# A change to a kernel

A Trainium2 kernel in raw Bass. Each change is traced through the code before it is run; then its result is given, and at the end why.

## The inputs

From the reference program:

~~~python
D_MODEL = 1024
BATCH = 1
SEQ = 1024
DEPTH = 1
CHUNK = 64
Q_BLOCK = 128
PLE_DIM = 256
D_FF = 4 * D_MODEL
EPS = 1e-6
GLA_HEADS = 4
GLA_DK = D_MODEL // 16
GLA_DV = D_MODEL // 8
GLA_GATE_RANK = 16
GLA_TAU = 16.0
GLA_WIDTH = GLA_HEADS * GLA_DV
MLA_HEADS = 8
MLA_NOPE = 64
MLA_ROPE = 32
MLA_V = 64
MLA_QK = MLA_NOPE + MLA_ROPE
MLA_Q_RANK = 256
MLA_KV_RANK = 128
MLA_WIDTH = MLA_HEADS * MLA_V
ROPE_THETA = 10000.0
D_MIX = GLA_WIDTH + MLA_WIDTH
IN_SPLITS = (GLA_HEADS * GLA_DK, GLA_HEADS * GLA_DK, GLA_WIDTH, GLA_GATE_RANK,
             GLA_WIDTH, MLA_Q_RANK, MLA_KV_RANK, MLA_ROPE)
D_IN = (GLA_HEADS * GLA_DK * 2 + GLA_WIDTH * 2 + GLA_GATE_RANK
        + MLA_Q_RANK + MLA_KV_RANK + MLA_ROPE)
POOL_WINDOWS = (2, 4, 8, 16)
N_POOL_GROUPS = len(POOL_WINDOWS)
POOL_WIDTH = D_MODEL // 2
POOL_GC = POOL_WIDTH // N_POOL_GROUPS
HEAD_DIM = 64
N_Q_HEADS = (D_MODEL // 2) // HEAD_DIM
N_KV_HEADS = 2
GROUP = N_Q_HEADS // N_KV_HEADS
WINDOW = 128
BLOCK = 128
def setup_inputs(seed=0):
    out = dict(first_inputs(seed))
    for name, value in second_inputs(seed + 1).items():
        if name != "x":
            out[name + "_2"] = value
    return out
def setup_inputs(seed=0):
    import zlib
    import numpy as np
    out = dict(_drawn_inputs(seed))
    spreads = {}
    factors = {'gla_gate_b': 2.89,
     'mla_q_norm': 6.879,
     'mla_kv_norm': 3.632,
     'qk_norm_q': 6.492,
     'qk_norm_k': 6.408,
     'ple_norm': 14.731,
     'b_ple_gate': 14.937,
     'b_in_2': 4.556,
     'attn_sinks_2': 8.0,
     'gla_gate_w2': 3.274,
     'gla_out_norm': 3.25}
    for name, (base, spread) in spreads.items():
        noise = np.random.default_rng([zlib.crc32(name.encode()), seed]).standard_normal(out[name].shape)
        drawn = base * np.exp(spread * noise) if base else spread * noise
        out[name] = __import__('jax').numpy.asarray(drawn.astype(out[name].dtype))
    for name, factor in factors.items():
        out[name] = (out[name] * factor).astype(out[name].dtype)
    return out
~~~

## The kernel

This version passes the check below. Parts that the changes do not touch are left out, as marked.

~~~python
import math
from contextlib import ExitStack
import concourse.bass as bass
import numpy as np
from concourse import mybir
F32 = mybir.dt.float32
F32R = mybir.dt.float32r
I32 = mybir.dt.int32
ACT = mybir.ActivationFunctionType
ALU = mybir.AluOpType
AX_X = mybir.AxisListType.X
P = 128
S = 1024
D = 1024
DT = D // P
HALF = 512
WIN = S // P
EPS = 1e-6
CHUNK = 64
GH, GDK, GDV, GRANK = 4, 64, 128, 16
NCH = S // CHUNK
MH, NOPE, ROPE, QKD = 8, 64, 32, 96
LEVELS = [32, 16, 8, 4, 2, 1]
PIECES = [(qt, c0, min((qt + 1) * P - c0, HALF)) for qt in range(WIN) for c0 in range(0, (qt + 1) * P, HALF)]
PIECES_T = [(half, kt, max(half * HALF, kt * P), (half + 1) * HALF - max(half * HALF, kt * P))
            for half in range(2) for kt in range(4 * half + 4)]
HD, NQ, NKV = 64, 8, 2
POOL_W = (2, 4, 8, 16)
NEG = -1e30
B_PP, B_WIN, B_WOUT, B_MLP1 = 0, 2, 18, 26
# ... lines 31 to 36 left out
def build(nc, t):
    ctx = ExitStack()
    with ctx:
        base = (nc.sbuf_base + 31) // 32 * 32
        nc.bump_sbuf(int(207.75 * 1024) + base - nc.sbuf_base)
        def at(name, shape, kb, dt=F32):
            return nc.alloc_sbuf_tensor_at(name, shape, dt, offset=base + int(kb * 1024))
        def sem(name):
            return ctx.enter_context(nc.semaphore(name))
        XB, PB, QB_, WB, TB, RB, CB = 0, 32, 96, 160, 184, 192, 204
        X = at("X", [P, DT, S], XB)
        opP_hi, opP_lo = at("opP_hi", [P, DT, S], PB, F32R), at("opP_lo", [P, DT, S], PB + 32, F32R)
        opQ_hi, opQ_lo = at("opQ_hi", [P, DT, S], QB_, F32R), at("opQ_lo", [P, DT, S], QB_ + 32, F32R)
        w_stage = at("w_stage", [P, 2, 1024], WB)
        w_hi, w_lo = at("w_hi", [P, 2, 1024], WB + 8, F32R), at("w_lo", [P, 2, 1024], WB + 16, F32R)
        T = at("T", [P, 2, S], TB)
# ... lines 53 to 56 left out
        ident = at("ident", [P, P], CB + 0.5)
        col = at("col", [P, NCOL], CB + 1)
        small = at("small", [P, 64], CB + 1.5)
        eps_c, one_c, halfpi_c = small[:, 0:1], small[:, 1:2], small[:, 2:3]
        p_hi, p_lo = at("p_hi", [P, 2, S], QB_, F32R), at("p_lo", [P, 2, S], QB_ + 8, F32R)
        p_f = at("p_f", [P, 2, S], QB_ + 16)
        ppout = at("ppout", [P, DT, S], QB_ + 32)
        Z = at("Z", [P, 16, S], QB_)
# ... lines 65 to 71 stand in the diff
        lmask = at("lmask", [P, len(LEVELS), CHUNK], RB + 9.5, I32)
        SC = at("SC", [P, 2, 2, WIN, P], PB)
        ST8 = at("ST8", [P, 2, NCH, P], PB + 16)
        KDT = at("KDT", [P, WIN, 256], PB + 32)
        QX = at("QX", [P, 2, S], PB + 40)
        SQG = at("SQG", [P, 2, S], PB + 48)
        decay = small[:, 8:40]
        head_root = [KE[h // 2][:, h % 2, :] for h in range(GH)]
        head_gate = [E[:, 0, :], E[:, 1, :], Bc[:, 0, :], Bc[:, 1, :]]
        LSQ = at("LSQ", [P, 3, S], XB)
        LRT = at("LRT", [P, 2, S], XB + 16)
        QK = at("QK", [P, 2, 2, S], XB)
        SQ = at("SQ", [P, 2, S], XB + 16)
        SW = at("SW", [P, 2, S], XB + 24)
        RR = at("RR", [P, 2, S], PB)
        CT, SN = at("CT", [P, S], PB + 8), at("SN", [P, S], PB + 12)
        PT = at("PT", [P, 4, HALF], PB + 32)
        VA = at("VA", [P, 2, WIN, P], PB + 40)
# ... lines 90 to 93 left out
        mrow = at("mrow", [P, P], QB_ + 20.5)
        pos_i = at("pos_i", [P, S], XB + 28, I32)
        ang, kf, ki = at("ang", [P, S], PB + 56), at("kf", [P, S], PB + 60), at("ki", [P, S], XB + 24, I32)
        mx8 = small[:, 40:48]
        mxb = small[:, 48:52]
        Z2 = at("Z2", [P, 10, S], QB_)
        tabC, tabS = at("tabC", [P, S], QB_ + 40), at("tabS", [P, S], QB_ + 44)
        swq = at("swq", [P, 4, S], XB + 16)
# ... lines 102 to 112 stand in the diff
        icnt = at("icnt", [P, 4, 16], CB + 1.75)
        m8, e8, d8, r8 = (small[:, 48 + 0:56], small[:, 56:64], small[:, 8:16], small[:, 16:24])
        nm8 = small[:, 24:32]
        Xre = at("Xre", [P, DT, S], PB + 32)
        ps = ctx.enter_context(nc.psum_tensor("ps", [P, 8, HALF], F32))
        def banks(a, n):
            return ps[:, a:a + n, :].rearrange("p a b -> p (a b)")
        w_landed = [sem("w_landed0"), sem("w_landed1")]
        w_hi_done, w_lo_done = sem("w_hi_done"), sem("w_lo_done")
        mm_done, evac_done = sem("mm_done"), sem("evac_done")
        operand_hi, operand_ready = sem("operand_hi"), sem("operand_ready")
        sq_done, ssq_done, stat_done, r_done = sem("sq_done"), sem("ssq_done"), sem("stat_done"), sem("r_done")
        x_landed = [sem(f"x_landed{k}") for k in range(DT)]
        x_back = [sem("x_back0"), sem("x_back1")]
        p_landed, cst_landed, ones_set = sem("p_landed"), sem("cst_landed"), sem("ones_set")
        pp_mm, pp_evac, pp_spilled = sem("pp_mm"), sem("pp_evac"), sem("pp_spilled")
        act_step, dve_step, pool_step = sem("act_step"), sem("dve_step"), sem("pool_step")
        relu_sq = sem("relu_sq")
# ... lines 131 to 143 stand in the diff
            return ap.to_broadcast(shape)
        class Link:
            def __init__(self, eng, steps):
                self.eng, self.steps, self.n = eng, steps, 0
            def __call__(self, ins):
                ins.then_inc(self.steps, 1)
                self.n += 1
                self.eng.wait_ge(self.steps, self.n)
        def tile(ap, n):
            return ap[:, n, :] if isinstance(n, int) else ap[:, bass.ds(n, 1), :].rearrange("p a b -> p (a b)")
# ... lines 154 to 168 left out
        def _(sp):
            def load(b, turn, n, slot):
                if not (isinstance(b, int) and b < 2):
                    sp.wait_ge(w_lo_done, b - 1)
                sp.dma_start(w_stage[:, slot, :], t["w_stream"][bass.ds(b * P, P), :]).then_inc(w_landed[slot], 16)
# ... lines 174 to 176 left out
            sp.wait_ge(evac_done, B_WOUT)
            def head_weights(h, slot):
                if not isinstance(h, int) or h >= 2:
                    sp.wait_ge(m["job"], h * 12 - 20)
                sp.dma_start(wq_h[:, slot, :], t["w_uq"][bass.ds(h * P, P), :]).then_inc(m[f"w{slot}"], 16)
                sp.dma_start(wk_h[:, slot, :], t["w_uk"][bass.ds(h * P, P), :]).then_inc(m[f"w{slot}"], 16)
            def swap(h, slot):
                sp.wait_ge(m["nrm"], h * 2 + 2)
                if not isinstance(h, int) or h >= 1:
                    sp.wait_ge(m["rope"], h)
                sp.dma_start(SW[64:80, :, :], QK[80:96, slot, :, :]).then_inc(m["swap"], 16)
                sp.dma_start(SW[80:96, :, :], QK[64:80, slot, :, :]).then_inc(m["swap"], 16)
# ... lines 189 to 198 left out
            def residual(k, turn, slot):
                if not isinstance(k, int):
                    sp.wait_ge(x_back[slot], turn * 16)
                sp.dma_start(tile(X, k), t["xT"][bass.ds(k * P, P), :]).then_inc(x_back[slot], 16)
# ... lines 203 to 210 left out
        def _(pool):
            link = Link(pool, pool_step)
            pool.dma_start(col[:, :], t["cols"]).then_inc(cst_landed, 16)
            pool.dma_start(ident[:, :], t["ident"]).then_inc(cst_landed, 16)
# ... lines 215 to 219 left out
            pool.memset(one_c, 1.0).then_inc(ones_set, 1)
            pool.memset(halfpi_c, math.pi / 2).then_inc(ones_set, 1)
            pool.wait_ge(pp_evac, 8)
            pool.dma_start(t["pp_spill"].rearrange("(k p) n -> p k n", p=P), ppout[:, :, :]).then_inc(pp_spilled, 16)
            pool.wait_ge(ssq_done, 9)
            pool.dma_start(gw2[0:GRANK, :], t["gw2"]).then_inc(g["w2"], 16)
            pool.dma_start(lmask[:, :, :], t["lmask"]).then_inc(g["consts"], 16)
            pool.dma_start(dmask[:, :], t["dmask"]).then_inc(g["consts"], 16)
# ... lines 228 to 233 stand in the diff
            pool.wait_ge(g["gated"], GH)
            pool.dma_start(pos_i[64:96, :], t["positions"].partition_broadcast(ROPE)).then_inc(m["misc"], 16)
            pool.wait_ge(g["fin"], GH)
            pool.memset(QK[96:97, :, 1, :], -1.0).then_inc(m["consts"], 1)
            pool.wait_ge(m["consts"], 1)
            pool.memset(VA[:, 0, :, 64:128], 1.0).then_inc(m["consts"], 1)
            pool.wait_ge(m["consts"], 2)
            pool.memset(VA[:, 1, :, 0:64], 1.0).then_inc(m["consts"], 1)
            pool.wait_ge(m["consts"], 3)
            pool.memset(mrow[0:1, 0:64], 0.0).then_inc(m["consts"], 1)
            pool.wait_ge(m["consts"], 4)
            pool.memset(mrow[0:1, 64:128], NEG).then_inc(m["consts"], 1)
            pool.wait_ge(m["sin"], 2)
            with pool.Fori(0, MH) as h:
                pool.wait_ge(m["swap"], h * 32 + 32)
                pool.tensor_tensor(SW[64:96, :, :], SW[64:96, :, :], bc(SN[64:96, :].unsqueeze(1), [ROPE, 2, S]), ALU.mult)\
                    .then_inc(m["swn"], 1)
# ... lines 251 to 253 left out
            with pool.Fori(1, DT) as i:
                pool.wait_ge(pp_used, i)
                pool.wait_ge(pp_spilled, 16)
                pool.dma_start(T[:, 1, :], t["pp_spill"][bass.ds(i * P, P), :]).then_inc(pp_back, 16)
            pool.wait_ge(x_upd, DT)
            pool.dma_start(t["x_spill"].rearrange("(k p) n -> p k n", p=P), X[:, :, :]).then_inc(s["spill"], 16)
            pool.wait_ge(mm_done, B_WIN2)
            pool.dma_start(tabC[:, :], t["tabC"]).then_inc(s["consts"], 16)
            pool.dma_start(tabS[:, :], t["tabS"]).then_inc(s["consts"], 16)
            pool.dma_start(icnt[:, :, :], t["icnt"]).then_inc(s["consts"], 16)
            pool.wait_ge(r_done, 4)
            pool.dma_start(wpool[:, :, :], t["w_pool"]).then_inc(s["consts"], 16)
            pool.wait_ge(s["spill"], 16)
            pool.memset(kpad[:, 0:P], 0.0).then_inc(s["zero"], 1)
            pool.memset(vpad[:, 0, :], 0.0).then_inc(s["zero"], 1)
            pool.memset(swk[:, :], 0.0).then_inc(s["zero"], 1)
            pool.memset(swq[:, :, :], 0.0).then_inc(s["zero"], 1)
            pool.wait_ge(s["zero"], 4)
            for z, sw, tiles in ((8, swq[:, :, :], slice(4, 8)), (9, swk[:, :].unsqueeze(1), slice(8, 9))):
                pool.wait_ge(s["z"], z)
                for a in (0, 64):
                    for u, v in ((a, a + 8), (a + 8, a)):
                        pool.dma_start(sw[u:u + 8], Z2[v:v + 8, tiles, :]).then_inc(s["swap"], 16)
            pool.wait_ge(s["swap"], 128)
            pool.wait_ge(s["consts"], 64)
            for sw, n in ((swq[:, :, :], 4), (swk[:, :].unsqueeze(1), 1)):
                pool.tensor_tensor(sw, sw, bc(tabS[:, :].unsqueeze(1), [P, n, S]), ALU.mult).then_inc(s["swn"], 1)
            pool.wait_ge(s["pool"], 4)
            pool.dma_start(mask2[:, :, :], t["mask2"]).then_inc(s["consts"], 16)
            pool.wait_ge(mm_done, B_WO2)
# ... lines 284 to 293 left out
            pool.wait_ge(mm_done, B_MLP2 + 56)
# ... lines 295 to 301 left out
        def _(act):
# ... lines 303 to 308 left out
            def settle(done=ones_set, value=4):
                act.wait_ge(done, value)
# ... lines 311 to 440 left out
            act.sem_inc(m["exp"], 2)
# ... lines 442 to 469 left out
            def mlp(b0, hi, count0, last_group_steps):
                def up(gi):
                    def body(b, turn, n, slot, split_next=True):
# ... lines 473 to 476 left out
                        act.activation(tile(hi, n), T[:, slot, :], ACT.Copy).then_inc(operand_hi, 1)
# ... lines 478 to 523 left out
            for gi in range(4):
                act.wait_ge(s["pmm"], gi + 1)
                act.activation(X[:, gi, :], banks(2 * (gi % 2), 2), ACT.Copy,
                               scale=col[:, C_POOLS + gi:C_POOLS + gi + 1]).then_inc(s["y"], 1)
            for w in range(2):
                act.wait_ge(s["vtr"], w + 1)
                act.activation(vpad[:, 1 + 4 * w:5 + 4 * w, :].rearrange("p a b -> p (a b)"), ps[:, 4 + w, :], ACT.Copy)\
                   .then_inc(s["vtc"], 1)
            act.wait_ge(s["rope"], 2)
            act.wait_ge(r_done, 4)
            def blocks_in(n, slot):
                if not isinstance(n, int) or n >= 2:
                    act.wait_ge(s["qk"], n - 1)
                cols = bass.ds(n * P, P)
# ... lines 538 to 543 stand in the diff
                    act.wait_ge(s["tra"], n * 4)
                    act.wait_ge(s["den"], n)
                for h in range(NQ):
                    act.activation(P2[:, h, :], S2[:, h, :], ACT.Exp, bias=nm8[:, h:h + 1], accum_out=d8[:, h:h + 1])\
                       .then_inc(s["exp"], 1)
                act.activation(e8, m8, ACT.Exp).then_inc(s["exp"], 1)
            def attend(n, slot, more, blocks):
                for q in range(4):
                    act.wait_ge(s["tra"], n * 4 + (q + 1))
                    if q == 0:
                        act.wait_ge(s["pv"], n + 1)
                    act.activation(PT2[:, 2 * q:2 * q + 2, :, :].rearrange("p a b c -> p (a b c)"), ps[:, 4 + q % 2, :],
                                   ACT.Copy).then_inc(s["tca"], 1)
                if more:
# ... lines 558 to 570 stand in the diff
                attend(i * 2 + 1, 1, True, True)
            attend(6, 0, True, False)
            attend(7, 1, False, False)
            def split_y(k):
                if k == 0:
                    act.wait_ge(s["y"], 4)
                if k == 4:
                    act.wait_ge(s["otc"], 9)
                act.activation(opQ_hi[:, k, :], X[:, k, :], ACT.Copy).then_inc(operand_hi, 1)
            def merged(i, first):
                for j in range(2):
                    for q in range(3):
                        o = 3 * j + q
                        next_high(i * 6 + (B_MRG + o), i * 3 + (B_MRG + o) // 2, o % 2)
                        if first and o < 2:
# ... lines 586 to 595 left out
            for k in range(DT):
                act.wait_ge(s["mrg"], k + 2)
                if k == 0:
                    act.wait_ge(mm_done, B_WO2)
                act.activation(opQ_hi[:, k, :], X[:, k, :], ACT.Copy).then_inc(operand_hi, 1)
# ... lines 601 to 628 left out
        def _(v):
# ... lines 630 to 638 left out
            def low(hi, lo, src, count, n, cbase=None):
                v.wait_ge(operand_hi, n + (count + 1))
                h = tile(hi, n).bitcast(F32)
                if cbase is None:
                    ins = v.tensor_tensor(tile(lo, n), src, h, ALU.subtract)
                else:
                    ins = v.scalar_tensor_tensor(tile(lo, n), src, one(col, n + cbase), h, ALU.mult, ALU.subtract)
# ... lines 646 to 672 left out
            def win_step(b, turn, n, slot, split_next=True):
# ... lines 674 to 676 left out
                v.tensor_tensor(tile(Z, n), banks(2 * slot, 2), R[:, :], ALU.mult).then_inc(evac_done, 1)
# ... lines 678 to 683 left out
            for z in range(3):
                v.scalar_tensor_tensor(Z[:, z, :], Z[:, z, :], col[:, C_QN + z:C_QN + z + 1], LRT[:, z // 2, :],
                                       ALU.mult, ALU.mult).then_inc(m["lat"], 1)
            stream(v, B_WIN + 8, 4, win_step, 8)
            v.wait_ge(g["logit"], 2)
            for pr in range(2):
                v.tensor_scalar(KE[0][:, pr, :], banks(4 + 2 * pr, 2), col[:, C_GATEB + pr:C_GATEB + pr + 1], None,
                                ALU.add).then_inc(g["lin"], 1)
            stream(v, B_WIN + 12, 2, win_step, 12)
            v.wait_ge(g["soft"], 1)
            kef = KE[0][:, :, :].rearrange("p a b -> p (a b)")
            v.wait_ge(g["lin"], 2)
            link(v.scalar_tensor_tensor(kef, kef, 0.0, E[:, :, :].rearrange("p a b -> p (a b)"), ALU.min, ALU.subtract))
            v.wait_ge(m["lat"], 4)
            v.wait_ge(g["cum"], 1)
            for pr in range(2):
                v.tensor_tensor_scan(Bc[:, pr, :], reset[:, :], KE[0][:, pr, :], 0.0, ALU.mult, ALU.add).then_inc(g["cum"], 1)
            v.wait_ge(g["cum"], 3)
            v.sem_inc(g["cum"], 1)
            stream(v, B_WIN + 14, 2, win_step, 14)
            v.wait_ge(evac_done, B_WOUT)
            q_t, k_t = Z[:, 4:6, :], Z[:, 6:8, :]
# ... lines 706 to 708 left out
            v.wait_ge(g["exps"], 2)
            v.scalar_tensor_tensor(QX[:, :, :].rearrange("p a b -> p (a b)"), q_t.rearrange("p a b -> p (a b)"),
                                   GDK ** -0.5, E[:, :, :].rearrange("p a b -> p (a b)"), ALU.mult, ALU.mult)\
             .then_inc(g["states"], 1)
            v.wait_ge(g["states"], 1)
            v.tensor_tensor(Ef, bc(Bf[:, :, CHUNK - 1:CHUNK], chunks), Bf, ALU.subtract).then_inc(g["kdec"], 1)
            def diagonal(hf):
                v.wait_ge(g["lmm"], hf + 1)
                v.tensor_tensor(SC[:, hf, :, :, :].rearrange("p a w t -> p (a w) t"),
                                banks(4 * hf, 4).rearrange("p (x t) -> p x t", t=P),
                                bc(dmask[:, :].unsqueeze(1), [P, 2 * WIN, P]), ALU.mult).then_inc(g["lcp"], 1)
            v.wait_ge(g["consts"], 32)
            diagonal(0)
            v.wait_ge(g["exps"], 3)
            v.tensor_tensor(KE[0][:, :, :], k_t, E[:, :, :], ALU.mult).then_inc(g["kdec"], 1)
            diagonal(1)
            for pr in range(2):
                v.memset(ST8[:, pr, 0, :], 0.0).then_inc(g["states"], 1)
            def states(pr):
                v.wait_ge(g["upd"], pr + 1)
                for c in range(NCH - 1):
                    v.wait_ge(g["states"], 3 + pr * 15 + c if c else 3)
                    bank = 4 + 2 * (c % 2) + (c // 2) // 4
                    u = ps[:, bank, ((c // 2) % 4) * P:((c // 2) % 4 + 1) * P]
                    v.scalar_tensor_tensor(ST8[:, pr, c + 1, :], ST8[:, pr, c, :], decay[:, pr * NCH + c:pr * NCH + c + 1],
                                           u, ALU.mult, ALU.add).then_inc(g["states"], 1)
            def exponents(lv):
                size = LEVELS[lv]
                nodes = 2 * S // (2 * size)
                Bn = Bc[:, :, :].rearrange("p a b -> p (a b)").rearrange("p (n s l) -> p n s l", s=2, l=size)
                En = E[:, :, :].rearrange("p a b -> p (a b)").rearrange("p (n s l) -> p n s l", s=2, l=size)
                mid = bc(Bn[:, :, 0, size - 1:size], [P, nodes, size])
                if lv:
                    v.wait_ge(g["lk"], lv)
                else:
                    v.wait_ge(g["kdec"], 2)
                v.tensor_tensor(En[:, :, 1, :], Bn[:, :, 1, :], mid, ALU.subtract).then_inc(g["lexp"], 1)
# ... lines 746 to 770 stand in the diff
            states(0)
            for lv in range(len(LEVELS)):
                if lv < last:
                    exponents(lv + 1)
                merge(lv, 0)
                if lv < last:
                    factors(lv + 1)
                merge(lv, 1)
                if lv == 0:
                    states(1)
            for h in range(GH):
                gr = Z[:, 12 + h, :]
                v.wait_ge(g["sig"], h + 1)
                v.tensor_tensor(gr, gr, head_gate[h], ALU.mult).then_inc(g["gated"], 1)
# ... lines 785 to 798 left out
            for h in range(GH):
# ... lines 800 to 803 left out
                v.tensor_tensor(gr, gr, o, ALU.mult).then_inc(g["fin"], 1)
            def normalise(h, slot):
                v.wait_ge(m["rr"], h + 1)
                for a in range(2):
                    qk = QK[0:QKD, slot, a, :]
                    gain = col[0:QKD, C_QKQ + a:C_QKQ + a + 1]
                    v.scalar_tensor_tensor(qk, qk, gain, RR[0:QKD, a, :], ALU.mult, ALU.mult).then_inc(m["nrm"], 1)
            def rotate(h, slot):
                qk = QK[rows, slot, :, :]
                v.wait_ge(m["nrm"], h * 2 + 2)
                v.wait_ge(m["swap"], h * 32 + 32)
                if isinstance(h, int) and h == 0:
                    v.wait_ge(m["sin"], 2)
                v.tensor_tensor(qk, qk, bc(CT[rows, :].unsqueeze(1), [ROPE, 2, S]), ALU.mult).then_inc(m["angle"], 1)
                v.wait_ge(m["angle"], h + 2)
                v.wait_ge(m["swn"], h + 1)
                v.tensor_tensor(qk, qk, SW[rows, :, :], ALU.add).then_inc(m["rope"], 1)
            def maximum(h, u):
                qt, c0, width = PIECES[u]
                sc = ps[:, u % 2, 0:width]
                v.wait_ge(m["scores"], h * 12 + (u + 1))
                if c0 + width == (qt + 1) * P:
                    v.memset(sc[0:64, width - 64:width], NEG).then_inc(m["corner"], 1)
                    v.wait_ge(m["corner"], h * 8 + (qt + 1))
                dst = mx8[:, qt:qt + 1] if c0 == 0 else mxb[:, qt - 4:qt - 3]
                v.tensor_reduce(dst, sc, AX_X, ALU.max).then_inc(m["red"], 1)
            def output(h, n, slot, half):
                o, sums = slice(64 * slot, 64 * slot + 64), slice(64 - 64 * slot, 128 - 64 * slot)
                v.wait_ge(m["pv"], h * 12 + (8 if half == 0 else 16))
                v.wait_ge(m["ofree"], h * 2 + (2 + half))
                v.reciprocal(T[o, half, 0:HALF], ps[sums, 4 + half, :]).then_inc(m["inv"], 1)
                v.wait_ge(m["inv"], h * 2 + (1 + half))
                dst = Z[o, 8 + n, half * HALF:(half + 1) * HALF] if isinstance(n, int) else \
                    Z[o, bass.ds(n + 8, 1), half * HALF:(half + 1) * HALF].rearrange("p a b -> p (a b)")
                v.tensor_tensor(dst, ps[o, 4 + half, :], T[o, half, 0:HALF], ALU.mult).then_inc(m["ofree"], 1)
# ... lines 839 to 843 left out
                        v.sem_inc(m["mx"], 1)
# ... lines 845 to 847 left out
                v.tensor_tensor(mx8[:, 4:8], mx8[:, 4:8], mxb, ALU.max).then_inc(m["mx"], 1)
# ... lines 849 to 935 left out
            def gate_step(b, turn, n, slot, split_next=True):
# ... lines 937 to 942 left out
                v.tensor_tensor(T[:, 0, :], T[:, 0, :], T[:, 1, :], ALU.mult).then_inc(pp_used, 1)
# ... lines 944 to 951 left out
            v.wait_ge(mm_done, B_WIN2)
            def win2_step(b, turn, n, slot, split_next=True):
                if split_next:
                    next_low(b, turn, slot)
                v.wait_ge(mm_done, b + 1)
                v.tensor_tensor(tile(Z2, n), banks(2 * slot, 2), R[:, :], ALU.mult).then_inc(evac_done, 1)
            def pooled(gi):
# ... lines 959 to 961 left out
                src, step, slot = u, 1, 0
                while step < width:
                    dst = T[:, slot, :]
                    v.tensor_copy(dst[:, 0:step], src[:, 0:step]).then_inc(dve_step, 1)
                    link.n += 1
                    link(v.tensor_tensor(dst[:, step:S], src[:, step:S], src[:, 0:S - step], ALU.add))
                    src, step, slot = dst, step * 2, 1 - slot
# ... lines 969 to 976 left out
            for n in range(0, 10, 2):
                if n:
                    if n == 2:
                        v.wait_ge(s["consts"], 64)
# ... lines 981 to 983 left out
            v.wait_ge(s["swap"], 128)
            q_z = Z2[:, 4:8, :]
            v.wait_ge(s["z"], 9)
            v.tensor_tensor(Z2[:, 8, :], Z2[:, 8, :], tabC[:, :], ALU.mult).then_inc(dve_step, 1)
            link.n += 1
            link(v.tensor_tensor(q_z, q_z, bc(tabC[:, :].unsqueeze(1), [P, 4, S]), ALU.mult))
            v.wait_ge(s["swn"], 1)
            v.tensor_tensor(q_z, q_z, swq[:, :, :], ALU.add).then_inc(s["rope"], 1)
            v.wait_ge(s["swn"], 2)
            v.tensor_tensor(kpad[:, P:P + S], Z2[:, 8, :], swk[:, :], ALU.add).then_inc(s["rope"], 1)
            v.wait_ge(s["rope"], 2)
            v.wait_ge(s["consts"], 80)
            sink = col[:, C_SINK:C_SINK + NQ]
            def shift(n, first):
                v.wait_ge(s["qk"], n + 1)
                if not isinstance(n, int) or n >= 1:
                    v.wait_ge(s["exp"], n * 9)
                mk = mask2[:, 0 if first else 1, :]
                v.scalar_tensor_tensor(S2[:, :, :], banks(0, 4).rearrange("p (h k) -> p h k", k=256), HD ** -0.5,
                                       bc(mk.unsqueeze(1), [P, NQ, 256]), ALU.mult, ALU.add).then_inc(s["sc"], 1)
                v.wait_ge(s["sc"], n * 5 + 1)
                v.tensor_reduce(m8, S2[:, :, :], AX_X, ALU.max).then_inc(s["sc"], 1)
                v.wait_ge(s["sc"], n * 5 + 2)
                v.tensor_tensor(m8, m8, sink, ALU.max).then_inc(s["sc"], 1)
                v.wait_ge(s["sc"], n * 5 + 3)
                v.tensor_scalar(nm8, m8, -1.0, None, ALU.mult).then_inc(s["sc"], 1)
                v.wait_ge(s["sc"], n * 5 + 4)
# ... lines 1011 to 1034 stand in the diff
                    n = i * 2 + j
                    for q in range(2):
                        o = 3 * j + q
                        b = i * 6 + (B_MRG + o)
                        next_low(b, None, o % 2)
                        if first and o < 2:
                            for k in range(4 * o, 4 * o + 4):
                                low(opQ_hi, opQ_lo, X[:, k, :], O_Y, k)
                        v.wait_ge(mm_done, b + 1)
                        v.wait_ge(s["mrg"], n + 1)
                        v.tensor_tensor(T[:, q, :], banks(2 * (o % 2), 2), R[:, :], ALU.mult).then_inc(evac_done, 1)
# ... lines 1046 to 1048 left out
                    v.wait_ge(mm_done, b + 1)
                    v.wait_ge(s["sig"], n * 2 + 2)
                    v.tensor_tensor(T[:, 0, :], T[:, 0, :], banks(4, 2), ALU.mult).then_inc(s["ptmp"], 1)
                    v.tensor_tensor(T[:, 1, :], T[:, 1, :], banks(6, 2), ALU.mult).then_inc(s["ptmp"], 1)
                    v.wait_ge(s["ptmp"], n * 2 + 2)
                    v.sem_inc(evac_done, 1)
# ... lines 1055 to 1062 left out
            def wo2_step(b, turn, n, slot):
                next_low(b, turn, slot)
                v.wait_ge(mm_done, b + 1)
                v.tensor_copy(tile(X, n), banks(2 * slot, 2)).then_inc(evac_done, 1)
# ... lines 1067 to 1072 left out
            v.sem_inc(ssq_done, 9)
            def scaled(k):
                v.scalar_tensor_tensor(X[:, k, :], X[:, k, :], col[:, C_MIXPOST + k:C_MIXPOST + k + 1], R[:, :],
                                       ALU.mult, ALU.mult).then_inc(s["scaled"], 1)
# ... lines 1077 to 1082 left out
            def down2():
# ... lines 1084 to 1088 left out
                v.wait_ge(mm_done, B_END)
                v.tensor_tensor(X[:, 7, :], X[:, 7, :], banks(2, 2), ALU.add).then_inc(evac_done, 1)
# ... lines 1091 to 1100 left out
        def _(pe):
# ... lines 1102 to 1134 left out
            for b in range(2):
# ... lines 1136 to 1145 left out
                pe.sem_inc(mm_done, 1)
# ... lines 1147 to 1159 left out
            pe.wait_ge(m["ln"], 2)
            pe.wait_ge(g["w2"], 16)
            for pr in range(2):
# ... lines 1163 to 1165 left out
                mm.then_inc(g["logit"], 1)
            stream(pe, B_WIN + 8, 6, w_in)
            pe.wait_ge(g["lin"], 2)
            pe.wait_ge(evac_done, B_WIN + 12)
            for w in range(WIN):
                if w >= 2:
                    pe.wait_ge(g["trc"], w - 1)
                for f in range(4):
                    mm = pe.transpose(ps[:, 4 + w % 2, f * P:(f + 1) * P], Z[:, 8 + f, w * P:(w + 1) * P], ident[:, :])
                mm.then_inc(g["tr"], 1)
            stream(pe, B_WIN + 14, 2, w_in)
            def scores(bank, par, k_src, q_src, width):
                r = slice(64 * par, 64 * par + 64)
                for pr in range(2):
                    for w in range(WIN):
                        at_ = (pr * WIN + w) * width
                        mm = pe.matmul(banks(bank, 2 * width // 64)[:, at_:at_ + width], k_src(r, pr, w), q_src(r, pr, w),
                                       start=True, stop=True)
                return mm
            pe.wait_ge(evac_done, B_WOUT)
            pe.wait_ge(g["trc"], WIN)
            for par in range(2):
                scores(4 * par, par, lambda r, pr, w: Z[r, 6 + pr, w * P:(w + 1) * P],
                       lambda r, pr, w: Z[r, 4 + pr, w * P:(w + 1) * P], P).then_inc(g["lmm"], 1)
            pe.wait_ge(g["kdec"], 2)
            pe.wait_ge(g["lcp"], 1)
            for w in range(WIN):
                if w >= 2:
                    pe.wait_ge(g["trc"], WIN + w - 1)
                for pr in range(2):
                    mm = pe.transpose(ps[:, w % 2, pr * P:(pr + 1) * P], KE[0][:, pr, w * P:(w + 1) * P], ident[:, :])
                mm.then_inc(g["tr"], 1)
            pe.wait_ge(g["trc"], 2 * WIN)
            pe.wait_ge(g["lcp"], 2)
            def updates(pr):
                for c in range(NCH):
                    toks = slice(64 * (c % 2), 64 * (c % 2) + 64)
                    bank = 4 + 2 * (c % 2) + (c // 2) // 4
                    for hp in range(2):
                        h = 2 * pr + hp
                        mm = pe.matmul(ps[64 * hp:64 * hp + 64, bank, ((c // 2) % 4) * P:((c // 2) % 4 + 1) * P],
                                       KDT[toks, c // 2, h * 64:(h + 1) * 64], VT[toks, c // 2, h * P:(h + 1) * P],
                                       start=True, stop=True)
# ... lines 1209 to 1222 stand in the diff
            pe.wait_ge(g["lcp"], 2 + 2 * len(LEVELS))
            pe.wait_ge(g["states"], 3 + 30)
            def outputs(h):
                pr, r = h // 2, slice(64 * (h % 2), 64 * (h % 2) + 64)
                for w in range(WIN):
                    dst = banks(2 * h, 2)[:, w * P:(w + 1) * P]
                    pe.matmul(dst, VT[:, w, h * P:(h + 1) * P], SC[:, h % 2, pr, w, :], start=True, stop=False)
                    for x in range(2):
                        c = 2 * w + x
                        mm = pe.matmul(dst[:, 64 * x:64 * x + 64], ST8[r, pr, c, :], QX[r, pr, c * 64:(c + 1) * 64],
# ... lines 1233 to 1247 left out
            pe.wait_ge(g["ln"], GH)
# ... lines 1249 to 1251 left out
            def make(h, slot, j):
                bank, cols = 6 + j % 2, slice(j % 2 * HALF, (j % 2 + 1) * HALF)
                job(h * 12 + j)
                if j == 0:
                    pe.wait_ge(m[f"w{slot}"], (h - slot) * 16 + 32)
                    if not isinstance(h, int) or h >= 1:
                        pe.wait_ge(m["st"], h * 12 - 11)
                        pe.wait_ge(m["pv"], h * 12 - 8)
# ... lines 1260 to 1275 left out
            def scores_of(h, slot, u):
                qt, c0, width = PIECES[u]
                if u == 0:
                    pe.wait_ge(m["rope"], h + 1)
                pe.wait_ge(m["red"], h * 12 + (u + 1))
                pe.matmul(ps[:, u % 2, 0:width], QK[0:QKD, slot, 0, qt * P:(qt + 1) * P],
                          QK[0:QKD, slot, 1, c0:c0 + width], start=True, stop=True).then_inc(m["scores"], 1)
            def maxima(h, more, r):
                g = h * 12 + (12 + (10 if more else 0) + r)
                job(g)
                pe.wait_ge(m["mx"], h * 2 + (r + 1))
# ... lines 1287 to 1289 left out
            def scores_t(h, slot, more, u):
                half, kt, q0, width = PIECES_T[u]
# ... lines 1292 to 1300 left out
            def values(h, slot, u):
                half, kt, q0, width = PIECES_T[u]
# ... lines 1303 to 1308 left out
            def head(h, slot, more):
                if isinstance(h, int) and h == 0:
                    pe.wait_ge(m["consts"], 5)
# ... lines 1312 to 1323 left out
            pe.sem_inc(m["st"], 1)
            pe.sem_inc(m["pv"], 4)
# ... lines 1326 to 1328 left out
            pe.sem_inc(m["job"], 2)
# ... lines 1330 to 1334 left out
            pe.wait_ge(m["exp"], 12 * MH + 2)
# ... lines 1336 to 1353 left out
            for gi in range(4):
# ... lines 1355 to 1360 left out
                mm.then_inc(s["pmm"], 1)
            pe.wait_ge(s["z"], 10)
            for w in range(2):
                for x in range(4):
                    mm = pe.transpose(ps[:, 4 + w, x * P:(x + 1) * P], Z2[:, 9, (4 * w + x) * P:(4 * w + x + 1) * P], ident[:, :])
                mm.then_inc(s["vtr"], 1)
            pe.wait_ge(s["vtc"], 2)
            pe.wait_ge(s["zero"], 2)
            pe.wait_ge(s["y"], 4)
            def scores2(n, slot):
                pe.wait_ge(s["blk"], n * 2 + 2)
                if not isinstance(n, int) or n >= 1:
                    pe.wait_ge(s["sc"], n * 5 - 4)
                for par in range(2):
                    for i in range(4):
                        h = 4 * par + i
# ... lines 1377 to 1419 stand in the diff
                    for q in range(2):
                        o = 3 * j + q
                        b = i * 6 + (B_MRG + o)
                        dense(opP_hi, opP_lo, None)(b, None, None, o % 2)
                    o = 3 * j + 2
                    b = i * 6 + (B_MRG + o)
                    pe.wait_ge(w_lo_done, b + 1)
                    pe.wait_ge(s["mrg"], i * 2 + (j + 1))
                    product(4, o % 2, wcols, opQ_hi, opQ_lo, range(4), lambda k: O_Y + k + 1)
                    product(6, o % 2, lambda x: wcols(x + 4), opQ_hi, opQ_lo, range(4, 8), lambda k: O_Y + k + 1)\
                        .then_inc(mm_done, 1)
            stream(pe, B_WO2, 8, dense(opQ_hi, opQ_lo, lambda k: O_WO2 + k + 1))
            statistic(4)
            def first_up(up):
# ... lines 1434 to 1445 left out
                pe.sem_inc(stat_done, 1)
                mm.then_inc(mm_done, 1)
# ... lines 1448 to 1451 left out
def _layout(i):
    c = np.ascontiguousarray
    f = {k: np.asarray(v) for k, v in i.items()}
    def blocks(w):
        k, n = w.shape
        return w.reshape(k // P, P, n // P, P).transpose(2, 1, 0, 3).reshape(n // P * P, k // P * P)
    w_in = f["w_in"][0]
    q, k, v, low, r, cq, ckv, kr = np.split(w_in, np.cumsum([256, 256, 512, 16, 512, 256, 128]), axis=1)
    z = np.zeros((D, 48), np.float32)
    misc = np.concatenate([low, z, kr, z[:, :32]], axis=1)
    wp = f["w_ple_proj"][0]
    pp = [wp[:, b * 512:(b + 1) * 512].reshape(2, P, 4, P).transpose(1, 2, 0, 3).reshape(P, 1024) for b in range(2)]
    w_out = f["w_out"][0]
    w_out = np.concatenate([w_out[512:], w_out[:512]], axis=0)
    def mlp(up, down):
        u, out = blocks(up), []
        for gi in range(4):
            out += [u[gi * 1024:(gi + 1) * 1024], blocks(down[gi * 1024:(gi + 1) * 1024])]
        return out
# ... lines 1471 to 1477 stand in the diff
    stream = np.concatenate(
        pp + [blocks(np.concatenate([cq, ckv, misc, q, k, v, r], axis=1)), blocks(w_out)]
        + mlp(f["w_mlp_up"][0], f["w_mlp_down"][0]) + [blocks(f["w_ple_gate"][0])]
        + [blocks(np.concatenate([w2[:, :512], q2, w2[:, 1024:1280]], axis=1))] + merge
        + [blocks(f["w_out_2"][0])] + mlp(f["w_up_2"][0], f["w_down_2"][0]), axis=0)
    def vec(a):
        a = a.reshape(-1)
        if a.size % P:
            a = np.concatenate([a, np.zeros(P - a.size % P, a.dtype)])
        return a.reshape(-1, P).T
    b2 = f["b_in_2"][0]
    bq = b2[512:1024].reshape(2, 4, 64).transpose(1, 0, 2).reshape(-1)
    cols = np.concatenate(
# ... lines 1491 to 1497 left out
    lmask = np.zeros((P, len(LEVELS), CHUNK), np.int32)
    for lv, size in enumerate(LEVELS):
# ... lines 1500 to 1536 left out
~~~

## The check

Each version is built for the chip and then run in the instruction-level simulator with its race detector on. The run must end, and the outputs must be finite and agree with the reference within bounds. A version can fail by a data race, a semaphore race, a deadlock, NaN or inf, wrong values, a read of memory that it has not written, or a refusal by the build. The simulator fills memory that was never written with NaN and refuses most reads of bytes that still belong to an earlier tile.

## Change 1, to the kernel above

~~~diff
--- before.py
+++ after.py
@@ -65,7 +65,7 @@
         VT = at("VT", [P, WIN, 512], XB)
         Bc, E = at("Bc", [P, 2, S], XB + 16), at("E", [P, 2, S], XB + 24)
         KE = [at("KE0", [P, 2, S], TB), at("KE1", [P, 2, S], QB_ + 32)]
-        QE = [at("QE0", [P, S], QB_ + 40), at("QE1", [P, S], QB_ + 44)]
+        QE = [at("QE0", [P, 2, WIN, 2, CHUNK], QB_ + 40), at("QE1", [P, 2, WIN, 2, CHUNK], PB + 48)]
         reset = at("reset", [P, S], RB + 4)
         gw2 = at("gw2", [P, 256], RB + 8)
         dmask = at("dmask", [P, P], RB + 9)
@@ -102,11 +102,12 @@
         swk = at("swk", [P, S], QB_ + 48)
         kpad = at("kpad", [P, P + S], QB_ + 52)
         vpad = at("vpad", [P, WIN + 1, P], QB_ + 56.5)
-        O2 = at("O2", [P, 512], QB_ + 61)
         S2 = at("S2", [P, NQ, 256], QB_)
         P2 = at("P2", [P, NQ, 256], QB_ + 8)
         PT2 = at("PT2", [P, NQ, 2, P], QB_ + 40)
+        DG = at("DG", [P, NQ, P], QB_ + 16)
         kb2 = at("kb2", [P, 2, 256], QB_ + 48)
+        vb2 = at("vb2", [P, 2, 2, P], QB_ + 61)
         mask2 = at("mask2", [P, 2, 256], TB)
         qb2 = at("qb2", [P, 2, 4, P], RB + 8)
         wpool = at("wpool", [P, 4, P], RB + 4)
@@ -131,13 +132,13 @@
         pp_back, gated, pp_used, x_upd = sem("pp_back"), sem("gated"), sem("pp_used"), sem("x_upd")
         y_stored = sem("y_stored")
         g = {n: sem("gla_" + n) for n in (
-            "consts", "w2", "logit", "lin", "soft", "cum", "exps", "kdec", "ln", "tr", "trc", "upd", "states",
+            "consts", "w2", "zero", "logit", "lin", "soft", "cum", "exps", "kdec", "ln", "tr", "trc", "upd", "states",
             "lexp", "lq", "lk", "lmm", "lcp", "out", "oraw", "sq", "nst", "rn", "sig", "gated", "fin")}
         m = {n: sem("mla_" + n) for n in (
             "w0", "w1", "wv", "misc", "consts", "stat", "r", "lat", "angle", "sin", "job", "jev", "sq", "rr", "nrm",
             "swap", "swn", "rope", "scores", "corner", "red", "mx", "st", "exp", "pv", "inv", "ofree", "krot", "ln")}
         s = {n: sem("swa_" + n) for n in (
-            "consts", "z", "pool", "ptmp", "pmm", "y", "vtr", "vtc", "zero", "swap", "rope", "swn", "blk", "qk", "sc", "mx",
+            "consts", "z", "pool", "ptmp", "pmm", "y", "vtr", "vtc", "zero", "swap", "rope", "swn", "blk", "vb", "qk", "sc", "mx",
             "exp", "den", "tra", "tca", "pv", "on", "otr", "otc", "spill", "sig", "mrg", "mt", "sqsum", "scaled")}
         fin, x2_spilled = sem("fin"), sem("x2_spilled")
         def bc(ap, shape):
@@ -228,6 +229,10 @@
             pool.wait_ge(stat_done, 1)
             link(pool.memset(reset[:, :], 1.0))
             pool.memset(reset[:, :].rearrange("p (c k) -> p c k", k=CHUNK)[:, :, 0:1], 0.0).then_inc(g["cum"], 1)
+            pool.wait_ge(g["tr"], WIN)
+            pool.memset(QE[0][:, :, :, :, :], 0.0).then_inc(g["zero"], 1)
+            pool.wait_ge(mm_done, B_WOUT)
+            pool.memset(QE[1][:, :, :, :, :], 0.0).then_inc(g["zero"], 1)
             pool.wait_ge(evac_done, B_WOUT)
             pool.dma_start(wv_m[:, :], t["w_uv"]).then_inc(m["wv"], 16)
             pool.dma_start(freq[64:96, :], t["freq"]).then_inc(m["misc"], 16)
@@ -538,6 +543,11 @@
                 settle()
                 act.activation(qb2[:, slot, :, :], Z2[:, 4:8, cols], ACT.Copy).then_inc(s["blk"], 1)
                 act.activation(kb2[:, slot, :], kpad[:, bass.ds(n * P, 2 * P)], ACT.Copy).then_inc(s["blk"], 1)
+            def values_in(n, slot):
+                if not isinstance(n, int) or n >= 2:
+                    act.wait_ge(s["pv"], n)
+                settle()
+                act.activation(vb2[:, slot, :, :], vpad[:, bass.ds(n, 2), :], ACT.Copy).then_inc(s["vb"], 1)
             def weights(n):
                 act.wait_ge(s["mx"], n + 1)
                 if not isinstance(n, int) or n >= 1:
@@ -558,13 +568,19 @@
                     weights(n + 1)
                 if blocks:
                     blocks_in(n + 2, slot)
-                act.wait_ge(s["otr"], n + 2)
+                act.wait_ge(s["pv"], n + 2)
                 settle()
-                act.activation(X[:, 4:8, bass.ds(n * P, P)], ps[:, 6, :].rearrange("p (a b) -> p a b", a=4), ACT.Copy)\
+                act.activation(X[:, 4:8, bass.ds(n * P, P)], ps[:, 6 + slot, :].rearrange("p (a b) -> p a b", a=4), ACT.Copy)\
                    .then_inc(s["otc"], 1)
+                if blocks:
+                    values_in(n + 2, slot)
             act.sem_inc(s["otc"], 1)
             blocks_in(0, 0)
             blocks_in(1, 1)
+            act.wait_ge(s["vtc"], 2)
+            act.wait_ge(s["zero"], 4)
+            values_in(0, 0)
+            values_in(1, 1)
             weights(0)
             with act.Fori(0, 3) as i:
                 attend(i * 2, 0, True, True)
@@ -746,25 +762,35 @@
                 v.tensor_tensor(En[:, :, 0, :], mid, Bn[:, :, 0, :], ALU.subtract).then_inc(g["lexp"], 1)
             def factors(lv):
                 size = LEVELS[lv]
-                En = E[:, :, :].rearrange("p a b -> p (a b)").rearrange("p (n s l) -> p n s l", s=2, l=size)
-                qn = q_t.rearrange("p a b -> p (a b)").rearrange("p (n s l) -> p n s l", s=2, l=size)
                 v.wait_ge(g["exps"], 4 + lv)
                 if lv == 0:
                     v.wait_ge(g["tr"], 2 * WIN)
                 if lv >= 2:
-                    v.wait_ge(g["lmm"], 2 * lv)
-                v.scalar_tensor_tensor(QE[lv % 2][:, :].rearrange("p (n l) -> p n l", l=size), qn[:, :, 1, :],
-                                       GDK ** -0.5, En[:, :, 1, :], ALU.mult, ALU.mult).then_inc(g["lq"], 1)
-                v.tensor_tensor(KE[lv % 2][:, :, :], k_t, E[:, :, :], ALU.mult).then_inc(g["lk"], 1)
-            def merge(lv, par):
+                    v.wait_ge(g["lmm"], 1 + lv)
+                else:
+                    v.wait_ge(g["zero"], 2)
+                for par in range(2):
+                    r = slice(64 * par, 64 * par + 64)
+                    dst = QE[lv % 2][r, :, :, par, :].rearrange("p a w t -> p (a w) t").rearrange("p x (n l) -> p x n l", l=size)
+                    qh = q_t[r].rearrange("p a b -> p (a b)").rearrange("p (x n s l) -> p x n s l", x=2 * WIN, s=2, l=size)
+                    eh = E[r, :, :].rearrange("p a b -> p (a b)").rearrange("p (x n s l) -> p x n s l", x=2 * WIN, s=2, l=size)
+                    v.scalar_tensor_tensor(dst, qh[:, :, :, 1, :], GDK ** -0.5, eh[:, :, :, 1, :], ALU.mult, ALU.mult)\
+                     .then_inc(g["lq"], 1)
+                left = lambda ap: ap.rearrange("p a b -> p (a b)").rearrange("p (n s l) -> p n s l", s=2, l=size)[:, :, 0, :]
+                if lv == 1:
+                    v.tensor_tensor(KE[1][:, :, :], k_t, E[:, :, :], ALU.mult).then_inc(g["lk"], 1)
+                else:
+                    v.tensor_tensor(left(KE[lv % 2][:, :, :]), left(k_t), left(E[:, :, :]), ALU.mult).then_inc(g["lk"], 1)
+            def merge(lv, pr):
                 size = LEVELS[lv]
-                v.wait_ge(g["lmm"], 3 + 2 * lv + par)
-                v.wait_ge(g["lcp"], 2 + 2 * lv + par)
-                right = SC[:, par, :, :, :].rearrange("p b w t -> p (b w) t").rearrange(
-                    "p x (n s l) -> p x n s l", s=2, l=size)[:, :, :, 1, :]
-                msk = bc(lmask[:, lv:lv + 1, :].rearrange("p a (n l) -> p a n l", l=size), [P, 2 * WIN, CHUNK // size, size])
-                v.copy_predicated(right, msk, banks(2 * par, 2).rearrange("p (x n l) -> p x n l", x=2 * WIN, l=size))\
-                 .then_inc(g["lcp"], 1)
+                v.wait_ge(g["lmm"], 3 + lv)
+                v.wait_ge(g["lcp"], 2 + 2 * lv + pr)
+                right = SC[:, :, pr, :, :].rearrange("p b w (n s l) -> p b w n s l", s=2, l=size)[:, :, :, :, 1, :]
+                msk = lmask[:, lv, :].rearrange("p (n l) -> p n l", l=size)
+                src = banks(2 * pr, 2).rearrange("p (w b n l) -> p b w n l", w=WIN, b=2, l=size)
+                for par in range(2):
+                    ins = v.copy_predicated(right[:, par], bc(msk.unsqueeze(1), [P, WIN, CHUNK // size, size]), src[:, par])
+                ins.then_inc(g["lcp"], 1)
             last = len(LEVELS) - 1
             exponents(0)
             factors(0)
@@ -1011,24 +1037,19 @@
                 v.tensor_tensor(m8, sink, m8, ALU.subtract).then_inc(s["mx"], 1)
             def reciprocals(n):
                 v.wait_ge(s["exp"], n * 9 + 9)
-                if not isinstance(n, int) or n >= 1:
-                    v.wait_ge(s["on"], n)
                 v.tensor_tensor(r8, d8, e8, ALU.add).then_inc(s["sc"], 1)
                 v.wait_ge(s["sc"], n * 5 + 5)
                 v.reciprocal(r8, r8).then_inc(s["den"], 1)
-            def output2(n):
                 v.wait_ge(s["den"], n + 1)
-                v.wait_ge(s["pv"], n + 2)
-                v.wait_ge(s["otr"], n + 1)
-                v.tensor_tensor(O2[:, :].rearrange("p (h d) -> p h d", d=HD), ps[:, 7, :].rearrange("p (h d) -> p h d", d=HD),
-                                bc(r8.unsqueeze(2), [P, NQ, HD]), ALU.mult).then_inc(s["on"], 1)
+                if not isinstance(n, int) or n >= 1:
+                    v.wait_ge(s["tra"], n * 4)
+                v.tensor_tensor(DG[:, :, :], bc(ident[:, :].unsqueeze(1), [P, NQ, P]), bc(r8.unsqueeze(2), [P, NQ, P]),
+                                ALU.mult).then_inc(s["on"], 1)
             shift(0, True)
             reciprocals(0)
             with v.Fori(0, 7) as i:
                 shift(i + 1, False)
-                output2(i)
                 reciprocals(i + 1)
-            output2(7)
             v.sem_inc(s["mrg"], 1)
             def merged(i, first):
                 for j in range(2):
@@ -1209,14 +1230,15 @@
                 mm.then_inc(g["upd"], 1)
             updates(0)
             for lv in range(len(LEVELS)):
-                pe.wait_ge(g["lq"], lv + 1)
+                pe.wait_ge(g["lq"], 2 * lv + 2)
                 pe.wait_ge(g["lk"], lv + 1)
-                for par in range(2):
+                for pr in range(2):
                     if lv:
-                        pe.wait_ge(g["lcp"], 1 + 2 * lv + par)
-                    scores(2 * par, par, lambda r, pr, w: KE[lv % 2][r, pr, w * P:(w + 1) * P],
-                           lambda r, pr, w: QE[lv % 2][r, pr * HALF + w * 64:pr * HALF + (w + 1) * 64], 64)\
-                        .then_inc(g["lmm"], 1)
+                        pe.wait_ge(g["lcp"], 1 + 2 * lv + pr)
+                    for w in range(WIN):
+                        mm = pe.matmul(banks(2 * pr, 2)[:, w * P:(w + 1) * P], KE[lv % 2][:, pr, w * P:(w + 1) * P],
+                                       QE[lv % 2][:, pr, w, :, :], start=True, stop=True)
+                mm.then_inc(g["lmm"], 1)
                 if lv == 0:
                     pe.wait_ge(g["states"], 18)
                     updates(1)
@@ -1377,43 +1399,34 @@
                         mm = pe.matmul(banks(0, 4)[:, h * 256:(h + 1) * 256], qb2[64 * par:64 * par + 64, slot, i, :],
                                        kb2[64 * par:64 * par + 64, slot, :], start=True, stop=True)
                 mm.then_inc(s["qk"], 1)
-            def outputs_t(n):
-                pe.wait_ge(s["on"], n + 1)
-                pe.wait_ge(s["otc"], n + 1)
-                for f in range(4):
-                    mm = pe.transpose(ps[:, 6, f * P:(f + 1) * P], O2[:, f * P:(f + 1) * P], ident[:, :])
-                mm.then_inc(s["otr"], 1)
             def attend(n, slot, first, more):
                 if more:
                     scores2(n + 1, 1 - slot)
-                if not first:
-                    outputs_t(n - 1)
-                pe.wait_ge(s["exp"], n * 9 + 9)
+                pe.wait_ge(s["on"], n + 1)
                 for q in range(4):
                     if not first or q >= 2:
                         pe.wait_ge(s["tca"], n * 4 + (q - 1))
                     for x in range(4):
-                        mm = pe.transpose(ps[:, 4 + q % 2, x * P:(x + 1) * P], P2[:, 2 * q + x // 2, x % 2 * P:(x % 2 + 1) * P],
-                                          ident[:, :])
+                        h, kt = 2 * q + x // 2, x % 2
+                        mm = pe.matmul(ps[:, 4 + q % 2, x * P:(x + 1) * P], P2[:, h, kt * P:(kt + 1) * P], DG[:, h, :],
+                                       start=True, stop=True)
                     mm.then_inc(s["tra"], 1)
                 pe.wait_ge(s["tca"], n * 4 + 4)
-                if not first:
-                    pe.wait_ge(s["on"], n)
-                for h in range(NQ):
+                pe.wait_ge(s["vb"], n + 1)
+                if not isinstance(n, int) or n >= 2:
+                    pe.wait_ge(s["otc"], n - 1 + 1)
+                for grp in range(2):
                     for kt in range(2):
-                        mm = pe.matmul(ps[:, 7, h * HD:(h + 1) * HD], PT2[:, h, kt, :],
-                                       vpad[:, bass.ds(n + kt, 1), (h // 4) * HD:(h // 4 + 1) * HD].rearrange("p a b -> p (a b)"),
-                                       start=(kt == 0), stop=(kt == 1))
+                        mm = pe.matmul(ps[64 * grp:64 * grp + 64, 6 + slot, :], vb2[:, slot, kt, 64 * grp:64 * grp + 64],
+                                       PT2[:, 4 * grp:4 * grp + 4, kt, :], start=(kt == 0), stop=(kt == 1))
                 mm.then_inc(s["pv"], 1)
             pe.sem_inc(s["pv"], 1)
-            pe.sem_inc(s["otr"], 1)
             scores2(0, 0)
             attend(0, 0, True, True)
             with pe.Fori(0, 3) as i:
                 attend(i * 2 + 1, 1, False, True)
                 attend(i * 2 + 2, 0, False, True)
             attend(7, 1, False, False)
-            outputs_t(7)
             pe.wait_ge(s["sc"], 40)
             with pe.Fori(0, 4) as i:
                 for j in range(2):
@@ -1471,7 +1484,8 @@
     w2 = f["w_in_2"][0]
     q2 = w2[:, 512:1024].reshape(D, 2, 4, 64).transpose(0, 2, 1, 3).reshape(D, 512)
     gates = blocks(w2[:, 1280:])
-    br = blocks(np.concatenate([f["w_branch_pool_2"][0], f["w_branch_attn_2"][0]], axis=0))
+    attn = f["w_branch_attn_2"][0].reshape(2, 4, 64, D).transpose(1, 0, 2, 3).reshape(512, D)
+    br = blocks(np.concatenate([f["w_branch_pool_2"][0], attn], axis=0))
     merge = []
     for n in range(8):
         merge += [gates[n * P:(n + 1) * P], gates[(8 + n) * P:(9 + n) * P], br[n * P:(n + 1) * P]]
~~~

### Trace

1. Hunks in order.
 - QE0 becomes [P,2,WIN,2,CHUNK] (8 KiB) at QB_+40. QE1 becomes the same shape at PB+48.
 - O2 is dropped. DG [P,NQ,P] is added at QB_+16, and vb2 [P,2,2,P] at QB_+61.
 - Semaphores g["zero"] and s["vb"] are added.
 - Pool zeroes QE0 and QE1.
 - Act gains `values_in`, waits on pv instead of otr, reads bank 6+slot, and makes its first two vb2 fills before `weights(0)`.
 - Vector `factors` and `merge` are rewritten, with new lq/lmm counts and banks 2*pr.
 - Vector `output2` goes, and `reciprocals` writes DG.
 - PE levels use K=128 matmuls into banks 0-3.
 - PE `outputs_t` goes. P2 is multiplied by DG, and the PV output is transposed into bank 6+slot.
 - The rows of `w_branch_attn_2` are permuted.

2. QE placement. Z tile n lies at QB_+4n KiB, so QE0 (QB_+40..48) is Z tiles 10 and 11. Their last reads before QE0 are the V transposes, and pool waits `g["tr"], WIN` first. QE1 (PB+48..56) lies inside opP_lo, whose PE reads end at `mm_done, B_WOUT`, which pool also waits for. SQG shares PB+48; its writers are in lines left out, but a square of GLA outputs would follow the PE level matmuls. `v.wait_ge(g["zero"], 2)` orders both memsets before the levels 0 and 1 writes.

3. Level counts. The diagonal leaves lmm=2 and level lv makes it 3+lv, which is what `merge` waits for. `factors(2)` waits for 3, meaning level 0 is done; `factors(5)` waits for 6, meaning level 3 is done. lq gains 2 per level and PE waits 2lv+2. For bank reuse at lv=1, pr=0, PE waits lcp 3, which is 2 plus merge(0,0). For pr=1 it waits 4. These agree.

4. Level values. For size 32, dst is [64,16,2,32], and qh and eh sliced at s=1 have the same shape. All start at partition 0 or 64 together. The other head's half of QE is zero, so K=128 adds nothing while KE stays finite. KE0's right halves hold the earlier kdec product and KE1 is written whole at lv 1, so neither is unwritten. In `merge`, the src split (w b n l) matches the matmul columns w*128+par*64+t. Only the second copy_predicated increments. The Trainium skill's TensorE page gives ScalarE and VectorE strict FIFO queues, but does it promise that the second completion covers the first? It does not spell that out; the question remains small.

5. PV shape and layout. P2 [q,k] as lhsT times DG=diag(r8) gives [k,q]*r[q]. The vb2 column half 64*grp contracts over k to [d, 4 heads x q], on partitions 64*grp. The X tile 4+a then holds (grp,d) of head 4*grp+a. The host permutation reshape(2,4,64,D).transpose(1,0,2,3) yields rows (a,grp,d), the same order. The two grp outputs sit in different quadrants, so their start flags do not clear each other.

6. PV counts. pv starts at 1 through sem_inc, and block n makes it n+2. Act attend(n) waits n+2. `values_in(2)` waits pv 2, block 0 done; `values_in(7)` waits 7, block 5 done. otc starts at 1; PE at n=2 waits 2, act block 0's bank 6 read; at n=7 it waits 7, block 5's read. PE waits vb n+1, supplied by one increment per block. No cycle: attend(0) on PE needs tca 4 and vb 1, and both precede act's pv wait.

7. Removed waits. PE dropped `exp n*9+9`, but `on n+1` follows vector's own wait for it. r8's old `on` wait goes with output2, and the self waits on sc in the following shift stand behind the DG read. DG reuse waits `tra, n*4`. The early `mrg` increment is harmless for banks 6-7, since product(6) waits for y tile 4, which act splits only after otc 9.

8. Does DG share bytes with something live? DG is 8*128*4 = 4096 bytes at QB_+16..20. Z2 is [P,10,S] at QB_, with tile n at QB_+4n, so DG is exactly Z2 tile 4. The live q lies in Z2[:,4:8,:]: `q_z = Z2[:, 4:8, :]`, and `blocks_in` reads `Z2[:, 4:8, cols]` for each block. S2 and P2 occupy only +0..16, tiles 0-3. So the only open question is when tile 4 is last read.

9. First trips. Act runs blocks_in(0), blocks_in(1), then weights(0). Vector reciprocals(0) waits exp 9, so DG(0) is written after those two reads. Act attend(0) copies PT2 after tra 1..4, then runs `weights(n + 1)` = weights(1), then `blocks_in(n + 2, slot)` = blocks_in(2). That reads Z2 tile 4, columns 256..383, bytes 1024..1535 of DG's range. Since tra needs `on 1`, this read always sees DG(0) instead of q. Diagonal values replace one q tile (heads 0 and 4), so block 2's scores are wrong.

10. Is any pair unordered? Vector reciprocals(1) waits `exp 18`, completed by the last activation of weights(1), then its own sc and den, and `tra 4`, which PE reached in attend(0). It then writes all of DG. Act's blocks_in(2) follows weights(1) and waits only `qk 1` and settle. Nothing vector waits for comes after that act read: exp 18 is before it, tra 4 is before it, and blk is waited for only by PE scores2(2) in attend(1), which is not in vector's path to DG(1). So act's read of tile 4 and vector's DG(1) write overlap in bytes with no order.

11. A middle trip agrees. For n=3, act runs weights(4), then blocks_in(5), while reciprocals(4) waits exp 45 and tra 16, both before blocks_in(5). The same pair recurs in each of the trips that call blocks_in. No later read of Z2 remains after blocks_in(7).

12. Other space. vb2 is 2*2*128*4 = 2 KiB at QB_+61..63. vpad is 4.5 KiB at +56.5..61, kpad ends at +56.5, kb2 is +48..50 and PT2 +40..48, so vb2 is clear. qb2's move into RB is unchanged. Only DG collides.

13. Weighing. The DG overlap with Z2 tile 4 is certain. It gives wrong q for blocks 2 to 7 on every schedule, and also an unordered act read against the vector write of DG(1). Wrong values would appear only when outputs are compared at the end, while the race detector meets the pair during the run, in the first attention trips. The forecast is a data race, with wrong values as the alternative if the detector does not report it.

Verdict before the run: it fails with a data race (chance of passing: 3 in 100).

### Result

The version read memory that it had not written, or went out of bounds.

~~~text
RuntimeError: Attempt to read data for sbuf tensor Z2_104 (id: 61) accessed memory that's potentially conflicting with
  - DG_114 (line 43, 
~~~

## Trying a fix

Steps 8 to 10 found this. The message's refused Z2_104 read (id 61) fits `blocks_in(2)` copying `Z2[:, 4:8, cols]`; DG_114 is DG at `QB_ + 16`, exactly Z2 tile 4. The message is cut after "line 43, ", so it names no reading line.

~~~diff
--- before.py
+++ after.py
@@ -106,5 +106,5 @@
         P2 = at("P2", [P, NQ, 256], QB_ + 8)
         PT2 = at("PT2", [P, NQ, 2, P], QB_ + 40)
-        DG = at("DG", [P, NQ, P], QB_ + 16)
+        DG = at("DG", [P, NQ, P], QB_ + 32)
         kb2 = at("kb2", [P, 2, 256], QB_ + 48)
         vb2 = at("vb2", [P, 2, 2, P], QB_ + 61)
~~~

DG's 4 KiB now fill QB_+32..36, Z2 tile 8. Its rope and swap reads end before vector passes `rope` 2 and `swap` 128, ahead of DG(0). The space is reused by opQ_lo tile 0, whose write follows act's split after `pv` 9, hence after the last DG read. PT2 starts at +40. The main risk is a second fault in the new PV products or a left-out user of tile 8. Chance of passing: 84 in 100.

The patched version passed the check.

The run confirms that DG at `QB_ + 32`, over Z2 tile 8, clears the refusal and that no second fault showed in the check; the patched version was not run on a chip. The patch cures the fault: tiles 4 to 7 keep the query data, while tile 8 is dead once `kpad` is built. The lines left out cannot be searched for another user of tile 8; for them the argument rests on the passing run. It adds no wait and gives up no part of the change. Step 10's race was never reported separately.

## Why change 1 failed

The check's description gives the rule: most reads of bytes that still belong to an earlier tile are refused. Here the waits order DG(0) before the read in `blocks_in(2)`, and they do not make that read a legal one: the bytes were last written as DG. Before the change no printed buffer of this windowed attention lay over query tiles 4 to 7: `S2` and `P2` end at QB_+16 KiB, and `O2` sat at QB_+61. A chip would be harmed as well (not run): the code orders the overwrite before the read, and queries for heads 0 and 4 become diagonal values.

The trace in hindsight. Steps 8 and 9 found the cause. Step 13 went wrong in ranking it: "Wrong values would appear only when outputs are compared at the end". It assumed that an ordered read of overwritten bytes raises nothing during the run. Step 9 had already shown that `blocks_in(2)` always meets DG(0), so the refusal is certain; step 10's race needs the later DG(1) write. The race itself looks sound, since `exp` 18 and `tra` 4 both precede the act read and `blk` does not gate DG(1). Step 12 speaks of "qb2's move into RB", but the `qb2` line is unchanged context and nothing moved.

To carry over. When a new buffer is placed by fixed offset over an older one, find the last read of the old name on the shared bytes. If such a read follows a write through the new name, and the old name has not been written again there in between, this checker refuses most such reads even when waits order the two, and a chip would read the new buffer's data.
